# A change to a kernel

A Trainium2 kernel in raw Bass. Each change is traced through the code before it is run; then its result is given, and at the end why.

## The inputs

From the reference program:

~~~python
D_MODEL = 1024
BATCH = 1
SEQ = 512
DEPTH = 1
C_CONV = 512
CONV_WIDTH = 31
RW_HEADS = 8
RW_HEAD_DIM = 64
RW_WIDTH = RW_HEADS * RW_HEAD_DIM
LORA_W = 32
LORA_A = 32
LORA_G = 96
N_BRANCH = 2
PK_HEADS = 8
PK_DIM = 256
PK_HALF = PK_DIM // 2
N_KEYS = 128
N_EXPERTS = N_KEYS * N_KEYS
PK_TOPK = 16
EXPERT_BLOCK = 128
NORM_EPS = 1e-6
LN_EPS = 1e-5
GN_EPS = 64e-5
COL_CONV = 2 * C_CONV
COL_RKV = 3 * RW_WIDTH
COL_LORA = LORA_W + LORA_A + LORA_G
COL_GATE = N_BRANCH * D_MODEL
D_IN = COL_CONV + COL_RKV + COL_LORA + COL_GATE
kernel_name = 'hybrid_conv_rwkv7_peer_block'
_drawn_inputs = setup_inputs
def setup_inputs(seed: int = 0) -> dict:
    key = jax.random.key(seed)
    ks = jax.random.split(key, 40)
    f32 = jnp.float32
    L = DEPTH
    def nrm(k, shape, std):
        return jax.random.normal(k, shape, f32) * std
    def ones_noise(k, shape, base=1.0):
        return base + 0.05 * jax.random.normal(k, shape, f32)
    return {
        'x': jax.random.normal(ks[0], (BATCH, SEQ, D_MODEL), f32),
        'norm_mix_g': ones_noise(ks[1], (L, D_MODEL)),
        'w_in': nrm(ks[2], (L, D_MODEL, D_IN), D_MODEL ** -0.5),
        'conv_dw': nrm(ks[3], (L, CONV_WIDTH, C_CONV), CONV_WIDTH ** -0.5),
        'conv_dw_b': nrm(ks[4], (L, C_CONV), 0.02),
        'conv_ln_g': ones_noise(ks[5], (L, C_CONV)),
        'conv_ln_b': nrm(ks[6], (L, C_CONV), 0.02),
        'conv_pw': nrm(ks[7], (L, C_CONV, D_MODEL), C_CONV ** -0.5),
        'conv_pw_b': nrm(ks[8], (L, D_MODEL), 0.02),
        'rw_mu': jax.random.uniform(ks[9], (L, COL_RKV + COL_LORA), f32),
        'rw_w0': jax.random.uniform(ks[10], (L, RW_WIDTH), f32, -5.0, -1.0),
        'rw_w2': nrm(ks[11], (L, LORA_W, RW_WIDTH), 0.3 * LORA_W ** -0.5),
        'rw_a0': nrm(ks[12], (L, RW_WIDTH), 0.1),
        'rw_a2': nrm(ks[13], (L, LORA_A, RW_WIDTH), LORA_A ** -0.5),
        'rw_g2': nrm(ks[14], (L, LORA_G, RW_WIDTH), LORA_G ** -0.5),
        'rw_k_k': ones_noise(ks[15], (L, RW_WIDTH), 0.85),
        'rw_k_a': ones_noise(ks[16], (L, RW_WIDTH)),
        'rw_r_k': nrm(ks[17], (L, RW_HEADS, RW_HEAD_DIM), 0.1),
        'rw_gn_g': ones_noise(ks[18], (L, RW_WIDTH)),
        'rw_gn_b': nrm(ks[19], (L, RW_WIDTH), 0.02),
        'rw_w_o': nrm(ks[20], (L, RW_WIDTH, D_MODEL), RW_WIDTH ** -0.5),
        'w_out': nrm(ks[21], (L, D_MODEL, D_MODEL), D_MODEL ** -0.5),
        'norm_ffn_g': ones_noise(ks[22], (L, D_MODEL)),
        'peer_wq': nrm(ks[23], (L, D_MODEL, PK_HEADS * PK_DIM), D_MODEL ** -0.5),
        'peer_keys': nrm(ks[24], (L, PK_HEADS, 2, N_KEYS, PK_HALF), PK_HALF ** -0.5),
        'peer_u': nrm(ks[25], (L, N_EXPERTS, D_MODEL), D_MODEL ** -0.5),
        'peer_v': nrm(ks[26], (L, N_EXPERTS, D_MODEL), 0.25),
        'norm_f_g': ones_noise(ks[27], (D_MODEL,)),
    }
def setup_inputs(seed=0):
    import zlib
    import numpy as np
    out = dict(_drawn_inputs(seed))
    spreads = {}
    factors = {'conv_dw_b': 3.136,
     'conv_ln_b': 4.842,
     'conv_pw_b': 3.677,
     'rw_w2': 5.589,
     'rw_a0': 3.529,
     'rw_k_k': 12.095,
     'rw_gn_g': 3.119,
     'rw_gn_b': 15.329,
     'conv_ln_g': 3.101,
     'norm_ffn_g': 3.207}
    for name, (base, spread) in spreads.items():
        noise = np.random.default_rng([zlib.crc32(name.encode()), seed]).standard_normal(out[name].shape)
        drawn = base * np.exp(spread * noise) if base else spread * noise
        out[name] = __import__('jax').numpy.asarray(drawn.astype(out[name].dtype))
    for name, factor in factors.items():
        out[name] = (out[name] * factor).astype(out[name].dtype)
    return out
~~~

## The kernel

This version passes the check below. Parts that the changes do not touch are left out, as marked.

~~~python
from contextlib import ExitStack
import numpy as np
import concourse.bass as bass
from concourse import mybir
F32 = mybir.dt.float32
F32R = mybir.dt.float32r
U32 = mybir.dt.uint32
U16 = mybir.dt.uint16
ALU = mybir.AluOpType
ACT = mybir.ActivationFunctionType
AX = mybir.AxisListType
P = 128
D, T = 1024, 512
DC = D // P
CB = 512 // P
TAPS = 31
HEADS, HD = 8, 64
# ... lines 18 to 24 left out
S_STRICT, S_INCL, S_E1, S_E1TI, S_E2, S_E4, S_E8, S_E16, S_E32, S_ID = range(10)
NSMALL = 10
VEC = [("gmix", DC), ("dw", CB * TAPS), ("dwb", CB), ("lng", CB), ("lnb", CB), ("pwb", DC), ("mu", 12),
       ("mua", 1), ("mub", 1), ("w0", CB), ("a0", CB), ("kk", CB), ("ka", CB), ("rk", CB), ("gng", CB),
# ... lines 29 to 56 left out
def build(nc, xT, consts, smalls, sels, reset, vecs, wlora, wall, w2a2, g2, keysT, uT, u_tab, v_tab, gfrow,
# ... lines 58 to 84 left out
    hH = at("hH", 93, [P, DC, T], F32R)
    hL = at("hL", 109, [P, DC, T], F32R)
# ... lines 87 to 111 left out
    lt, nn = pair("lt", 0, [P, HEADS, HD]), pair("nn", 2, [P, HEADS, HD])
    ws = pair("ws", 0, [P, HEADS, 2 * HD])
    xx, nt = pair("xx", 4, [P, HEADS, HD]), pair("nt", 6, [P, HEADS, HD])
# ... lines 115 to 201 left out
    def small(i):
        return sml[:, i, :].unsqueeze(1).unsqueeze(1).broadcast_to([P, 2, CB, HD])
    def heads(a):
        return a.rearrange("p (q c) n -> p q c n", q=2)
# ... lines 206 to 232 left out
    with ExitStack() as ctx:
        def sem(name):
            return ctx.enter_context(nc.semaphore(name))
        units = [ctx.enter_context(nc.psum_tensor(f"unit{i}", [P, 2, 512], F32)) for i in range(4)]
        bank = [units[i // 2][:, i % 2, :] for i in range(8)]
        filled = [sem(f"bank{i}_filled") for i in range(8)]
        taken = [sem(f"bank{i}_taken") for i in range(8)]
# ... lines 240 to 246 left out
        wh_ready, wl_ready = sem("wh_ready"), sem("wl_ready")
        wloh_ready, wlol_ready = sem("wloh_ready"), sem("wlol_ready")
        dve_order, pool_order = sem("dve_order"), sem("pool_order")
        h_new, h_high, h_split = sem("h_new"), sem("h_high"), sem("h_split")
        sq_ready = sem("sq_ready")
        xg_high, xg_split = sem("xg_high"), sem("xg_split")
        zero_ready = sem("zero_ready")
        lerp_part, lora_part, lora_ready = (sem(n) for n in [
            "lerp_part", "lora_part", "lora_ready"])
        kk_squared, kk_root, knorm_ready = sem("kk_squared"), sem("kk_root"), sem("knorm_ready")
        cum_ready, exps_ready, affine_ready, rr_ready = (sem(n) for n in [
            "cum_ready", "exps_ready", "affine_ready", "rr_ready"])
        rk_ready, feats_ready, bonus_ready = (sem(n) for n in [
            "rk_ready", "feats_ready", "bonus_ready"])
        ysq_ready, gdev_ready, o_high, o_ready = (sem(n) for n in ["ysq_ready", "gdev_ready", "o_high", "o_ready"])
        conv_out, cy_sq, cdev_ready, cy_scaled, cy_act, cy_swish, cy_high, cy_ready = (sem(n) for n in [
            "conv_out", "cy_sq", "cdev_ready", "cy_scaled", "cy_act", "cy_swish", "cy_high", "cy_ready"])
        gate_stored = [sem(f"gate{i}_stored") for i in range(2)]
        gate_loaded = [sem(f"gate{i}_loaded") for i in range(2)]
        mixed, mix_high = sem("mixed"), sem("mix_high")
        mix_ready, xr_loaded = sem("mix_ready"), sem("xr_loaded")
        best_sub, best_exp, oh2_ready, batch_begun = (sem(n) for n in [
            "best_sub", "best_exp", "oh2_ready", "batch_begun"])
        g_stored = [sem(f"g{i}_stored") for i in range(2)]
        ee_picked, ee_ready = sem("ee_picked"), sem("ee_ready")
        rh_ready, wmm_done, wst_ready = sem("rh_ready"), sem("wmm_done"), sem("wst_ready")
        wst_stored = [sem(f"wst{i}_stored") for i in range(2)]
        u_loaded = [sem(f"u{i}_loaded") for i in range(G)]
# ... lines 275 to 292 left out
        def wait_filled(eng, name):
            eng.wait_ge(filled[turn[name][0]], turn[name][1])
        def wait_taken(eng, name):
            eng.wait_ge(taken[turn[name][0]], turn[name][2])
        def fill_sem(name):
            return filled[turn[name][0]]
        def take_sem(name):
            return taken[turn[name][0]]
        def ps(name):
            return bank[turn[name][0]]
# ... lines 303 to 305 left out
        def _(pe):
            def begin(name, b):
                if takes[b]:
                    pe.wait_ge(taken[b], takes[b])
                fills[b] += 1
                takes[b] += 1
                turn[name] = (b, fills[b], takes[b])
                return bank[b]
# ... lines 314 to 334 left out
            def high_then_low(o, n, xH, xL, k0, k1, parts=None):
                for k in range(k0, k1):
                    if k == 0:
                        pe.wait_ge(wh_ready, n + 1)
                    if k == 2 * DC:
                        pe.wait_ge(wl_ready, n + 1)
                    c = k // 2 if k < 2 * DC else k - 2 * DC
                    if parts is not None and k < 2 * DC and k % 2 == 0:
                        pe.wait_ge(parts, c + 1)
                    w = wH if k < 2 * DC else wL
                    x = xL if k < 2 * DC and k % 2 else xH
                    last = mm(o[:, :], w[:, n % WSPL, c, :], x[:, c, :], k == 0, k == 3 * DC - 1)
                return last
            def project(name, b, n, xH, xL, parts=None):
                o = begin(name, b)
                high_then_low(o, n, xH, xL, 0, 3 * DC, parts).then_inc(fill_sem(name), 1)
            def mean_square(name, b, total, nth):
# ... lines 352 to 363 stand in the diff
            pe.wait_ge(s_cst, 80)
            mean_square("ms1", 0, rs, 0)
            pe.wait_ge(wlol_ready, 1)
            for name, b, lo, n in (("lora_a", 1, 0, LW + LA), ("lora_b", 2, LW + LA, LG)):
                o = begin(name, b)
                for c in range(DC):
                    pe.wait_ge(h_split, c + 1)
                    last = mm3(o[0:n, :], wloH[:, c, lo:lo + n], wloL[:, c, lo:lo + n], hH[:, c, :], hL[:, c, :],
                               c == 0, c == DC - 1)
                last.then_inc(fill_sem(name), 1)
            def key_norms():
# ... lines 375 to 380 left out
                last.then_inc(fill_sem("knorm"), 1)
# ... lines 382 to 387 left out
            def low_rank(t):
# ... lines 389 to 393 left out
                last_w.then_inc(fill_sem(f"zw{t}"), 1)
                last_a.then_inc(fill_sem(f"za{t}"), 1)
            def norm_back(t):
                u = begin_unit(f"knb{t}")
                pe.wait_ge(knorm_ready, 1)
                to_channels(u[:, 0, :], knorm[:, t, :]).then_inc(fill_sem(f"knb{t}"), 1)
            def products(t, which):
                f = {"n": nkt, "b": bh, "k": kh, "r": r_in[:, :, tile(t)]}
                names = ((("M", "n", "b"), ("MT", "b", "n")), (("ak", "k", "n"), ("rb", "b", "r")),
                         (("rq", "k", "r"),))[which]
                u = begin_unit(*[f"{name}{t}" for name, _, _ in names], *([f"rk{t}"] if which == 2 else []))
                pe.wait_ge(feats_ready, t + 1)
                for k, (name, l, r) in enumerate(names):
# ... lines 407 to 410 left out
                    last.then_inc(fill_sem(f"{name}{t}"), 1)
                if which == 2:
                    for k in range(2):
                        last = mm(u[:, k, 256:512], C(C_HEAD1), pk[:, 2 * k:2 * k + 2, :])
                    last.then_inc(fill_sem(f"rk{t}"), 1)
            def token_major(t):
                pe.wait_ge(feats_ready, t + 1)
                for parts in ((("nktT", nkt), ("vT", v_in[:, :, tile(t)])), (("beT", be), ("keT", ke))):
                    u = begin_unit(*[f"{name}{t}" for name, _ in parts])
                    for k, (name, src) in enumerate(parts):
                        for i in range(CB):
                            last = pe.transpose(u[:, k, i * P:(i + 1) * P], src[:, i, :], C(C_ID))
                        last.then_inc(fill_sem(f"{name}{t}"), 1)
# ... lines 424 to 428 left out
            def masked_value(a, b):
                u = begin_unit(f"MV{a}", f"MV{b}")
                for k, t in enumerate((a, b)):
                    wait_taken(pe, f"vT{t}")
                    wait_taken(pe, f"ak{t}")
                    by_head(u[:, k, :], mak[t % 2], v_tok[t % 2]).then_inc(fill_sem(f"MV{t}"), 1)
            def blocks_of(u, k, hp, to, l, l_at, r, r_at):
                i, o, s = to[hp]
                assert l_at[hp][1] == r_at[hp][1] == i
                cols = slice(256 * k + HD * (s % 4), 256 * k + HD * (s % 4) + HD)
                return mm(u[half(o), s // 4, cols], l[half(i), l_at[hp][2], :], r[half(i), r_at[hp][2], :])
            def level_x(lv, a, b):
                u = begin_unit(f"X{lv}_{a}", f"X{lv}_{b}")
                to = LAID_X[lv]
                for k, t in enumerate((a, b)):
                    if lv:
                        wait_taken(pe, f"N{lv - 1}_{t}")
                    else:
                        wait_taken(pe, f"rk{t}")
                    for hp in in_turn(to):
                        last = blocks_of(u, k, hp, to, lt[t % 2], PLAIN, nn[t % 2], LAID_N[lv - 1] if lv else PLAIN)
                last.then_inc(fill_sem(f"X{lv}_{a}"), 2)
            def level_n(lv, a, b):
                x_at, nt_at = LAID_X[lv], LAID_NT[lv - 1] if lv else PLAIN
                if lv == 4:
                    u = begin_unit(f"NT4_{a}", f"NT4_{b}")
                    for k, t in enumerate((a, b)):
                        wait_taken(pe, f"X4_{t}")
                        wait_taken(pe, f"NT3_{t}")
                        for hp in in_turn(LAID_NT[4]):
                            last = blocks_of(u, k, hp, LAID_NT[4], xx[t % 2], x_at, nt[t % 2], nt_at)
                    last.then_inc(fill_sem(f"NT4_{a}"), 2)
                    return
                if lv == 0:
                    u = begin_unit(f"N0_{a}", f"N0_{b}")
                    for k, t in enumerate((a, b)):
                        wait_taken(pe, f"X0_{t}")
                        for hp in in_turn(LAID_N[0]):
                            last = blocks_of(u, k, hp, LAID_N[0], nt[t % 2], PLAIN, xx[t % 2], x_at)
                    last.then_inc(fill_sem(f"N0_{a}"), 2)
                    u = begin_unit(f"NT0_{a}", f"NT0_{b}")
                    for k, t in enumerate((a, b)):
                        for hp in in_turn(LAID_NT[0]):
                            last = blocks_of(u, k, hp, LAID_NT[0], xx[t % 2], x_at, nt[t % 2], PLAIN)
                    last.then_inc(fill_sem(f"NT0_{a}"), 2)
                    return
                for t in (a, b):
# ... lines 476 to 478 left out
                    for hp in in_turn(LAID_N[lv]):
                        blocks_of(u, 0, hp, LAID_N[lv], nt[t % 2], nt_at, xx[t % 2], x_at)
                    for hp in in_turn(LAID_NT[lv]):
                        last = blocks_of(u, 1, hp, LAID_NT[lv], xx[t % 2], x_at, nt[t % 2], nt_at)
                    last.then_inc(fill_sem(f"N{lv}_{t}"), 2)
            def solved(t):
# ... lines 485 to 488 left out
                for k in range(2):
                    for hd in range(4):
                        for p in range(2):
                            last = mm(u[half(p), k, hd * P:(hd + 1) * P],
                                      nt[t % 2][half(p), LAID_NT[4][4 * k + hd, p][2], :],
                                      nm[t % 2][half(p), 4 * k + hd, :])
                last.then_inc(fill_sem(f"WS{t}"), 1)
            def transfer(t):
                s = t % 2
                u = begin_unit(f"at{t}", f"rt{t}")
                wait_taken(pe, f"WS{t}")
                wait_taken(pe, f"beT{t}")
                wait_taken(pe, f"rb{t}")
                for i in range(CB):
                    for p, q in ((0, 0), (1, 1), (0, 1), (1, 0)):
                        hd = q * CB + i
                        last = mm(u[half(q), p, i * P:(i + 1) * P], ws[s][half(p), hd, 0:HD], bm[s][half(p), hd, :])
                last.then_inc(fill_sem(f"at{t}"), 2)
            def inputs(t):
                s = t % 2
                u = begin_unit(f"B{t}", f"Y{t}")
                wait_taken(pe, f"keT{t}")
                wait_taken(pe, f"rq{t}")
                for i in range(CB):
                    for n in range(4):
                        for p, q in ((0, 0), (1, 1), (0, 1), (1, 0)):
                            hd = q * CB + i
                            o = u[half(q), p, 256 * (n % 2) + i * HD:256 * (n % 2) + (i + 1) * HD]
                            l, r = ((ke_tok[s][half(p), hd, :], v_tok[s][half(p), hd, :]),
                                    (v_tok[s][half(p), hd, :], mrk[s][half(p), hd, :]),
                                    (bm[s][half(p), hd, 0:HD], ws[s][half(p), hd, HD:]),
                                    (ws[s][half(p), hd, HD:], bm[s][half(p), hd, HD:]))[n]
                            last = mm(o, l, r, i == 0 and n == 0, i == CB - 1 and n == 3)
                last.then_inc(fill_sem(f"B{t}"), 2)
# ... lines 523 to 528 left out
            def chain(c):
# ... lines 530 to 536 left out
                last.then_inc(fill_sem(f"CH{c}"), 1)
            def state_out(t):
# ... lines 539 to 549 left out
                last.then_inc(fill_sem(f"SR{t}"), 1)
            def centre(t):
                u = begin_unit(f"gc{t}")
                wait_taken(pe, f"SR{t}")
                mm(u[:, 0, :], C(C_CENTER), yt[:, :, tile(t)]).then_inc(fill_sem(f"gc{t}"), 1)
            def group_square(t):
# ... lines 556 to 559 left out
                last.then_inc(fill_sem(f"gv{t}"), 1)
            def group_back(t):
# ... lines 562 to 566 left out
                last.then_inc(fill_sem(f"gr{t}"), 2)
            def conv_mean():
# ... lines 569 to 572 left out
                last.then_inc(fill_sem("cmean"), 1)
            def conv_square():
# ... lines 575 to 580 left out
                last.then_inc(fill_sem("cvar"), 1)
            def conv_back():
# ... lines 583 to 586 left out
                last.then_inc(fill_sem("cdev"), 1)
            units_free()
            pe.wait_ge(s_small, 32)
            for n in range(W_CONV):
                if n == 5:
                    key_norms()
                elif n == 6:
                    pe.wait_ge(lora_ready, 2)
                    low_rank(0)
                elif n == 7:
                    norm_back(0)
                whole(n)
            for k in range(3):
                products(0, k)
            first_half(12)
            low_rank(1)
            second_half(12)
# ... lines 604 to 612 stand in the diff
                level_x(lv, a, b)
                first_half(n)
                level_n(lv, a, b)
                for step, t in beside:
                    step(t)
                second_half(n)
            level(0, 15, 0, 1, [(low_rank, 2)])
            level(1, 16, 0, 1, [(norm_back, 2)])
            level(2, 17, 0, 1)
            level(3, 18, 0, 1)
# ... lines 623 to 634 stand in the diff
            chain(2)
            products(2, 1)
            first_half(21)
            chain(3)
            products(2, 2)
            state_out(1)
            norm_back(3)
            second_half(21)
            token_major(2)
            whole(22)
            whole(23)
            for k in range(3):
                products(3, k)
            whole(24)
            token_major(3)
            masked_value(2, 3)
            level(0, 25, 2, 3, [(centre, 0)])
            level(1, 26, 2, 3, [(group_square, 0), (centre, 1)])
            level(2, 27, 2, 3, [(group_back, 0), (group_square, 1)])
            level(3, 28, 2, 3, [(group_back, 1)])
            level(4, 29, 2, 3)
# ... lines 656 to 671 stand in the diff
            state_out(3)
            conv_square()
            group_square(2)
            centre(3)
            second_half(32)
            conv_back()
            group_back(2)
            group_square(3)
            first_half(33)
            group_back(3)
            second_half(33)
            whole(34)
            whole(35)
            units_free()
            for d in range(DC):
                n = W_P + d
                pe.wait_ge(wh_ready, n + 1)
                for name, b, c0, xH, xL, ready, per in ((f"pw{d}", 2 * (d % 2), 0, cyH, cyL, cy_ready, 1),
                                                        (f"wo{d}", 2 * (d % 2) + 1, CB, oH, oL, o_ready, 0)):
                    o = begin(name, b)
# ... lines 692 to 699 left out
                    last.then_inc(fill_sem(name), 1)
            for d in range(DC):
                project(f"wout{d}", 4 + d % 2, W_OUT + d, mixH, mixL, None if d else mix_ready)
            def key_scores(m):
                o = begin(f"sc{m}", 1 + m % 2)
# ... lines 705 to 708 left out
                last.then_inc(fill_sem(f"sc{m}"), 1)
# ... lines 710 to 716 left out
            o = begin("rt", 5)
            for t in range(TT):
                last = mm(o[:, t:t + 1], rs2[:, tile(t)], C(C_ID)[:, 0:1], t == 0, t == TT - 1)
            last.then_inc(fill_sem("rt"), 1)
            pe.wait_ge(ident_ready, 1)
            pe.wait_ge(h_split, 2 * DC)
            for k in range(2):
                o = begin(f"ht{k}", 6 + k)
# ... lines 725 to 728 left out
                last.then_inc(fill_sem(f"ht{k}"), 1)
            for k in range(2):
                o = begin(f"xs{k}", 3 * k)
                for c in range(DC // 2):
                    last = pe.transpose(o[:, c * P:(c + 1) * P], x1[:, 4 * k + c, TD:], C(C_ID))
                last.then_inc(fill_sem(f"xs{k}"), 1)
            def scores(n, s, quarter=None):
                for k in range(3 * DC) if quarter is None else range(6 * quarter, 6 * quarter + 6):
# ... lines 737 to 744 left out
                    last = mm(bank[4 + s][:, 0:TD], u[:, s, c, :], x[:, c, 0:TD], k == 0, k == 3 * DC - 1)
# ... lines 746 to 752 left out
            def across(name, b, src):
                o = begin(name, b)
                for t in range(DT):
                    last = pe.transpose(o[:, tile(t)], src(t), C(C_ID))
                last.then_inc(fill_sem(name), 1)
# ... lines 758 to 769 left out
            with pe.Fori(0, WI) as i:
                for j in range(4):
                    for b in range(4):
# ... lines 773 to 776 left out
                        o = bank[6 + b % 2]
# ... lines 778 to 909 left out
        def _(act):
# ... lines 911 to 940 left out
            for c in range(DC):
                act.wait_ge(h_new, c + 1)
                fn(hH[:, c, :], h[:, c, :], ACT.Copy).then_inc(h_high, 1)
# ... lines 944 to 951 left out
            def decay_and_a(t):
                if t:
                    act.wait_ge(feats_ready, t)
                for name, dst, col in (("zw", ld, "w0"), ("za", aa, "a0")):
                    wait_filled(act, f"{name}{t}")
                    for i in range(CB):
                        last = fn(dst[:, i, :], pu(f"{name}{t}")[:, name == "za", i * P:(i + 1) * P], ACT.Sigmoid,
                                  bias=vc(col, i))
                    last.then_inc(take_sem(f"{name}{t}"), 1)
                for i in range(CB):
                    fn(kn[:, i, :], k_in[:, i, tile(t)], ACT.Copy, scale=vc("kk", i))
                wait_taken(act, f"za{t}")
                for i in range(CB):
                    last = fn(k2[:, i, :], aa[:, i, :], ACT.Identity, scale=vc("ka", i), bias=omka[:, i:i + 1])
                last.then_inc(affine_ready, 1)
            def r_scaled(t):
                if t:
                    wait_filled(act, f"rk{t - 1}")
                for i in range(CB):
                    last = fn(pk[:, i, :], r_in[:, i, tile(t)], ACT.Copy, scale=vc("rk", i))
                last.then_inc(rr_ready, 1)
            def exps(t):
                act.wait_ge(cum_ready, t + 1)
                fn(em[:, :, :], cum[:, :, :], ACT.Exp, scale=DECAY)
                fn(ep[:, :, :], cum[:, :, :], ACT.Exp, scale=-DECAY)
                fn(ld[:, :, :], ld[:, :, :], ACT.Exp, scale=-DECAY).then_inc(exps_ready, 1)
            for n in range(W_CONV):
# ... lines 979 to 986 left out
                elif n == 5:
                    wait_taken(act, "knorm")
                    fn(knorm[:, :, :], knorm[:, :, :], ACT.Sqrt).then_inc(kk_root, 1)
                elif n == 6:
                    decay_and_a(0)
                elif n == 7:
                    exps(0)
                elif n == 8:
                    wait_taken(act, "w7")
                    r_scaled(0)
            def after_fill(n):
                wait_filled(act, f"w{n}")
                if n >= W_GATE:
                    k = n - W_GATE
                    if k >= 2:
                        act.wait_ge(gate_stored[k % 2], 16 * (k // 2))
                    fn(gst[:, k % 2, :], ps(f"w{n}")[:, :], ACT.Sigmoid).then_inc(take_sem(f"w{n}"), 1)
                elif n % 2 == 0:
                    if n > W_CONV:
                        wait_taken(act, f"w{n - 1}")
                    fn(sgb[:, :], ps(f"w{n}")[:, :], ACT.Sigmoid).then_inc(take_sem(f"w{n}"), 1)
                split_h(n + 2)
            def token_copies(t):
                s = t % 2
                for k, (name, dst) in enumerate((("nktT", nm[s][:, :, 0:HD]), ("vT", v_tok[s][:, :, :]),
                                                 ("beT", bm[s][:, :, 0:HD]), ("keT", ke_tok[s][:, :, :]))):
                    wait_filled(act, f"{name}{t}")
                    fn(heads(dst), pu(f"{name}{t}")[:, k % 2, :].rearrange("p (c q n) -> p q c n", q=2, n=HD),
# ... lines 1015 to 1020 left out
            def inverse_copies(lv, a, b):
                for i, t in enumerate((a, b)):
                    for k, (name, dst) in enumerate((("N", nn), ("NT", nt))):
# ... lines 1024 to 1034 left out
            def input_copies(t):
# ... lines 1036 to 1038 left out
                wait_taken(act, f"rk{t}")
                fn(by_chunk(yt, t), pu(f"Y{t}")[:, :, 256:].rearrange("p q (c n) -> p q c n", n=CHUNK),
                   ACT.Copy).then_inc(take_sem(f"Y{t}"), 1)
            def bonus_shift(t):
                wait_taken(act, f"rk{t}")
# ... lines 1044 to 1048 left out
                if t:
                    wait_filled(act, f"gv{t - 1}")
                src = pu(f"gc{t}")[:, 0, :].rearrange("p (c n) -> p c n", n=P)
                fn(gsq[:, :, :], src, ACT.Square).then_inc(ysq_ready, 1)
                fn(yt[:, :, tile(t)], src, ACT.Copy).then_inc(take_sem(f"gc{t}"), 1)
            def group_root(t):
                wait_filled(act, f"gv{t}")
                fn(gdev[:, t, :], pu(f"gv{t}")[:, 0, 0:HEADS], ACT.Sqrt, bias=vc("eps", 2), scale=1.0 / HD).then_inc(
                    take_sem(f"gv{t}"), 1)
            def o_split(t):
                wait_taken(act, f"gg{t}")
# ... lines 1060 to 1067 stand in the diff
            token_copies(1)
            value_copies(0, 1)
            inverse_copies(0, 0, 1)
            decay_and_a(2)
            after_fill(15)
            inverse_copies(1, 0, 1)
            r_scaled(2)
            after_fill(16)
            inverse_copies(2, 0, 1)
            exps(2)
            after_fill(17)
            inverse_copies(3, 0, 1)
            bonus_shift(0)
            after_fill(18)
            inverse_copies(4, 0, 1)
            bonus_shift(1)
# ... lines 1084 to 1092 stand in the diff
            after_fill(21)
            token_copies(2)
            after_fill(22)
            after_fill(23)
            after_fill(24)
            token_copies(3)
            value_copies(2, 3)
            inverse_copies(0, 2, 3)
            centred(0)
            after_fill(25)
            inverse_copies(1, 2, 3)
# ... lines 1104 to 1162 left out
            for m in range(2 * PKH):
# ... lines 1164 to 1171 left out
                elif 2 <= m < DC + 2:
# ... lines 1173 to 1190 left out
            def gelu(n, s):
                act.wait_ge(scores_done, n + 1)
                fn(ge[:, s, :], bank[4 + s][:, 0:TD], ACT.Gelu).then_inc(gelu_ready, 1)
# ... lines 1194 to 1230 left out
            def w_batches(i, j):
                for b in range(4):
                    act.wait_ge(wmm_done, 4 + 16 * i + 4 * j + b + 1)
                    o = 4 * (4 * (j % 2) + b)
                    fn(wst[:, j // 2, :, o:o + 4].rearrange("p e t -> p t e"),
                       bank[6 + b % 2][:, :].rearrange("p (t e) -> p t e", t=4), ACT.Copy).then_inc(wst_ready, 1)
# ... lines 1237 to 1299 left out
        def _(dve):
            count = [0]
            def tick(ins):
                count[0] += 1
                ins.then_inc(dve_order, 1)
                return count[0]
# ... lines 1306 to 1332 left out
            for c in range(DC + 1):
                if c < DC:
                    stt(h[:, c, :], xin[:, c, :], vc("gmix", c), rs[:, :], ALU.mult, ALU.mult).then_inc(h_new, 1)
                if c:
                    dve.wait_ge(h_high, c)
                    tt(hL[:, c - 1, :], h[:, c - 1, :], hH[:, c - 1, :], ALU.subtract).then_inc(h_split, 1)
# ... lines 1339 to 1346 left out
                wait_taken(dve, f"zw{t}")
                if t:
                    dve.wait_ge(exps_ready, t)
                tick(dve.tensor_tensor_scan(flat(cum[:, :, :]), rst[:, :], flat(ld[:, :, :]), 0.0, ALU.mult, ALU.add))
                after()
                tt(ld[:, :, :], cum[:, :, :], ld[:, :, :], ALU.subtract).then_inc(cum_ready, 1)
                dve.wait_ge(affine_ready, t + 1)
                tick(tt(k2[:, :, :], k_in[:, :, tile(t)], k2[:, :, :], ALU.mult))
            def key_unit(t):
                dve.wait_ge(affine_ready, t + 1)
# ... lines 1357 to 1363 stand in the diff
                wait_taken(dve, f"knb{t}")
                b_ = tick(stt(flat(bh[:, :, :]), flat(kn[:, :, :]), -1.0, flat(aa[:, :, :]), ALU.mult, ALU.mult))
                dve.wait_ge(rr_ready, t + 1)
                after(a)
                tt(pk[:, :, :], pk[:, :, :], k2[:, :, :], ALU.mult).then_inc(rk_ready, 1)
                dve.wait_ge(exps_ready, t + 1)
                e_ = tick(dve.tensor_copy(pend[:, t], ep[:, :, CHUNK - 1::CHUNK]))
                k_ = tick(tt(kh[:, :, :], k2[:, :, :], em[:, :, :], ALU.mult))
# ... lines 1372 to 1377 stand in the diff
                    return a[:, :, :].rearrange("p c (q n) -> p c q n", n=CHUNK)
                tick(tt(chunks(ke), chunks(kh), ends, ALU.mult))
                after(b_)
                tick(tt(chunks(be), chunks(bh), ends, ALU.mult))
                dve.wait_ge(rk_ready, t + 1)
                tt(r_in[:, :, tile(t)], r_in[:, :, tile(t)], ep[:, :, :], ALU.mult).then_inc(feats_ready, 1)
            def flat(a):
                return a.rearrange("p a b -> p (a b)")
            for n in range(W_CONV):
                dst = {"k": k_in, "r": r_in, "v": v_in}[KRV[n // CB]]
# ... lines 1388 to 1393 left out
                elif n == 5:
                    dve.wait_ge(kk_root, 1)
                    dve.reciprocal(flat(knorm[:, :, :]), flat(knorm[:, :, :])).then_inc(knorm_ready, 1)
                elif n == 7:
                    features_a(0)
                    key_unit(0)
                elif n == 9:
                    features_b(0)
# ... lines 1402 to 1405 left out
            def taps(k):
                for i, j in tap_order[done_taps[0]:done_taps[0] + k]:
                    done_taps[0] += 1
                    if j == 0:
                        wait_taken(dve, f"w{W_CONV + 2 * i + 1}")
                        ins = tsc(cy[:, i, :], glu[:, i, 0:T], vc("dw", i * TAPS), vc("dwb", i), ALU.mult, ALU.add)
                    else:
                        after(last_tap[i])
                        ins = stt(cy[:, i, :], glu[:, i, j:j + T], vc("dw", i * TAPS + j), cy[:, i, :],
                                  ALU.mult, ALU.add)
                    if j < TAPS - 1:
                        last_tap[i] = tick(ins)
                    else:
                        ins.then_inc(conv_out, 1)
            def after_fill(n):
                if n < W_GATE and n % 2:
                    i = (n - W_CONV) // 2
                    wait_taken(dve, f"w{n - 1}")
                    wait_filled(dve, f"w{n}")
                    tt(glu[:, i, TAPS - 1:], ps(f"w{n}")[:, :], sgb[:, :], ALU.mult).then_inc(take_sem(f"w{n}"), 1)
                split_l(n + 2)
            def part(name, k):
                return pu(name)[:, :, 256 * k:256 * k + 256].rearrange("p q (c n) -> p q c n", n=HD)
            def masks(t, which):
                s = t % 2
                if which == 0:
                    wait_filled(dve, f"MT{t}")
# ... lines 1433 to 1445 stand in the diff
                        tt(heads(dst), part(f"{name}{t}", k), small(m), ALU.mult).then_inc(take_sem(f"{name}{t}"), 1)
                else:
                    wait_filled(dve, f"rk{t}")
                    tt(heads(mrk[s][:, :, :]), part(f"rq{t}", 0), small(S_INCL), ALU.mult).then_inc(
                        take_sem(f"rq{t}"), 1)
                    tt(bonus[:, :, tile(t)].rearrange("p (q c) n -> p q c n", q=2),
                       pu(f"rk{t}")[:, :, 256:].rearrange("p q (c n) -> p q c n", n=P),
                       v_in[:, :, tile(t)].rearrange("p (q c) n -> p q c n", q=2), ALU.mult).then_inc(
                           take_sem(f"rk{t}"), 1)
            def level(lv, a, b):
                for k, t in enumerate((a, b)):
                    name = f"X{lv}_{t}"
                    wait_filled(dve, name)
                    tt(heads(xx[t % 2][:, :, :]), part(name, k),
                       small((S_E2, S_E4, S_E8, S_E16, S_E32)[lv]), ALU.mult).then_inc(take_sem(name), 1)
            def ends_diagonal(t):
                wait_filled(dve, f"NT4_{t}")
                return tick(tt(trans[t % 2][:, :, :, :], small(S_ID),
# ... lines 1464 to 1472 left out
            def chained(c):
                t, p = c // 2, c % 2
                wait_filled(dve, f"CH{c}")
                wait_taken(dve, f"B{t}")
                if c >= 4:
                    wait_filled(dve, f"SR{(c - 3) // 2}")
                tt(flat(state[(c + 1) % 4][:, :, :]), pu(f"CH{c}")[:, 0, 0:256], flat(bst[t % 2][:, p, :, :]),
                   ALU.add).then_inc(take_sem(f"CH{c}"), 1)
# ... lines 1481 to 1492 left out
            def group_out(t):
                wait_taken(dve, f"gc{t}")
                wait_filled(dve, f"gr{t}")
                for i in range(CB):
                    ins = stt(yt[:, i, tile(t)], yt[:, i, tile(t)], vc("gng", i), pu(f"gr{t}")[:, 0, i * P:(i + 1) * P],
                              ALU.mult, ALU.mult)
                ins.then_inc(take_sem(f"gr{t}"), 1)
                dve.wait_ge(bonus_ready, t + 1)
                wait_taken(dve, f"gr{t}")
                tick(tt(yt[:, :, tile(t)], yt[:, :, tile(t)], bonus[:, :, tile(t)], ALU.add))
                after()
                wait_filled(dve, f"gg{t}")
                tt(yt[:, :, tile(t)], yt[:, :, tile(t)], pu(f"gg{t}")[:, 1, :].rearrange("p (c n) -> p c n", n=P),
                   ALU.mult).then_inc(take_sem(f"gg{t}"), 1)
            def o_low(t):
# ... lines 1508 to 1523 stand in the diff
            level(1, 0, 1)
            after_fill(15)
            taps(10)
            level(2, 0, 1)
            key_unit(2)
            features_a(2)
            after_fill(16)
            taps(8)
# ... lines 1532 to 1538 stand in the diff
            marks = [ends_diagonal(t) for t in range(2)]
            after_fill(19)
# ... lines 1541 to 1563 stand in the diff
            level(0, 2, 3)
            taps(12)
            level(1, 2, 3)
            after_fill(25)
            taps(10)
            level(2, 2, 3)
# ... lines 1570 to 1593 stand in the diff
            wait_filled(dve, "cmean")
            for i in range(CB):
                last = tt(cy[:, i, :], cy[:, i, :], pu("cmean")[:, 0, :], ALU.subtract)
            last.then_inc(take_sem("cmean"), 1)
            after_fill(31)
            chained(6)
            state_added(3)
            wait_taken(dve, "cvar")
            dve.reciprocal(cdev[:, :], cdev[:, :]).then_inc(cdev_ready, 1)
            group_inverse(2)
# ... lines 1604 to 1610 left out
            group_out(2)
# ... lines 1612 to 1615 left out
            group_out(3)
# ... lines 1617 to 1846 left out
            dve.wait_ge(gf_loaded, 16)
            for n, t in enumerate((DT, *range(DT))):
                dve.wait_ge(rooted, n + 1)
                dve.reciprocal(rsf[:, t:t + 1], rsf[:, t:t + 1]).then_inc(inverted, 1)
                dve.wait_ge(inverted, n + 1)
                src = accs[:, :] if t == DT else acc[t][:, :, :].rearrange("p a b -> p (a b)")
                stt(yo[:, t, :], src, rsf[:, t:t + 1], gfb[:, :], ALU.mult, ALU.mult).then_inc(y_ready, 1)
        @block.gpsimd
        def _(pool):
            def store_gate(n):
                k = n - W_GATE
# ... lines 1858 to 1875 stand in the diff
            wait_taken(pool, f"wout{DC - 1}")
            pool.dma_start(keys[:, :, :], keysT).then_inc(s_keys, 16)
            for m in range(2 * PKH - 2):
                n = W_Q + m + 2
                pool.wait_ge(wh_ready, n + 1)
                pool.wait_ge(wl_ready, n)
                pool.tensor_tensor(wL[:, n % WSPL, :, :], wraw[:, n % WRAW, :, :], wH[:, n % WSPL, :, :],
                                   ALU.subtract).then_inc(wl_ready, 1)
                if 2 <= m < DC + 2:
                    pool.wait_ge(h_high, DC + m - 1)
                    pool.tensor_tensor(h2L[:, m - 2, :], h2f[:, m - 2, :], h2H[:, m - 2, :],
# ... lines 1887 to 1932 left out
def constants():
# ... lines 1934 to 1948 left out
    s[S_E1TI] = s[S_E1][:HD].T[np.arange(P) % HD] + s[S_ID]
# ... lines 1950 to 1957 left out
def kernel(x, norm_mix_g, w_in, conv_dw, conv_dw_b, conv_ln_g, conv_ln_b, conv_pw, conv_pw_b,
# ... lines 1959 to 1984 left out
    cols = {"gmix": columns(norm_mix_g[0]), "dw": dw, "dwb": columns(conv_dw_b[0]), "lng": columns(conv_ln_g[0]),
            "lnb": columns(conv_ln_b[0]), "pwb": columns(conv_pw_b[0]), "mu": columns(mu_krv),
            "mua": pad(mu[1536:1600]), "mub": pad(mu[1600:1696]), "w0": columns(rw_w0[0]), "a0": columns(rw_a0[0]),
            "kk": columns(rw_k_k[0]), "ka": columns(rw_k_a[0]), "rk": columns(np.asarray(rw_r_k)[0].reshape(-1)),
# ... lines 1989 to 2020 left out
~~~

## The check

Each version is built for the chip and then run in the instruction-level simulator with its race detector on. The run must end, and the outputs must be finite and agree with the reference within bounds. A version can fail by a data race, a semaphore race, a deadlock, NaN or inf, wrong values, a read of memory that it has not written, or a refusal by the build. The simulator fills memory that was never written with NaN and refuses most reads of bytes that still belong to an earlier tile.

## Change 1, to the kernel above

~~~diff
--- before.py
+++ after.py
@@ -352,12 +352,15 @@
                 o = begin(name, b)
                 pe.wait_ge(sum_grown, (nth + 1) * DC)
                 mm(o[:, :], C(C_M1024), total[:, :]).then_inc(filled[b], 1)
+            def piece(n, k0, k1):
+                o = begin(f"w{n}", 6 + n % 2) if k0 == 0 else bank[6 + n % 2]
+                last = high_then_low(o, n, hH, hL, k0, k1)
+                if k1 == 3 * DC:
+                    last.then_inc(fill_sem(f"w{n}"), 1)
             def first_half(n):
-                o = begin(f"w{n}", 6 + n % 2)
-                high_then_low(o, n, hH, hL, 0, 12)
+                piece(n, 0, 12)
             def second_half(n):
-                o = bank[6 + n % 2]
-                high_then_low(o, n, hH, hL, 12, 3 * DC).then_inc(fill_sem(f"w{n}"), 1)
+                piece(n, 12, 3 * DC)
             def whole(n):
                 first_half(n)
                 second_half(n)
@@ -604,9 +607,10 @@
             norm_back(1)
             token_major(0)
             whole(13)
-            whole(14)
+            piece(14, 0, 18)
             for k in range(3):
                 products(1, k)
+            piece(14, 18, 24)
             token_major(1)
             masked_value(0, 1)
             def level(lv, n, a, b, beside=()):
@@ -623,12 +627,14 @@
             level(4, 19, 0, 1)
             solved(0)
             solved(1)
+            first_half(20)
+            transfer(0)
+            inputs(0)
+            piece(20, 12, 18)
+            transfer(1)
+            inputs(1)
             low_rank(3)
-            first_half(20)
-            for t in range(2):
-                transfer(t)
-                inputs(t)
-            second_half(20)
+            piece(20, 18, 24)
             chain(1)
             state_out(0)
             products(2, 0)
@@ -656,16 +662,18 @@
             solved(2)
             solved(3)
             first_half(30)
-            for t in (2, 3):
-                transfer(t)
-                inputs(t)
-            second_half(30)
+            transfer(2)
+            inputs(2)
+            piece(30, 12, 18)
+            transfer(3)
+            inputs(3)
+            piece(30, 18, 24)
             chain(4)
             first_half(31)
             chain(5)
             state_out(2)
+            second_half(31)
             conv_mean()
-            second_half(31)
             chain(6)
             centre(2)
             first_half(32)
@@ -1060,8 +1068,8 @@
                 fn(oH[:, :, tile(t)], yt[:, :, tile(t)], ACT.Copy).then_inc(o_high, 1)
             decay_and_a(1)
             r_scaled(1)
+            exps(1)
             after_fill(12)
-            exps(1)
             token_copies(0)
             after_fill(13)
             after_fill(14)
@@ -1084,9 +1092,9 @@
             after_fill(19)
             solved_copy(0)
             solved_copy(1)
-            decay_and_a(3)
             input_copies(0)
             input_copies(1)
+            decay_and_a(3)
             after_fill(20)
             r_scaled(3)
             exps(3)
@@ -1357,7 +1365,7 @@
                 wait_filled(dve, f"knb{t}")
                 stt(flat(kn[:, :, :]), flat(kn[:, :, :]), -1.0, pu(f"knb{t}")[:, 0, :], ALU.mult, ALU.mult).then_inc(
                     take_sem(f"knb{t}"), 1)
-            def features_b(t):
+            def features_b(t, beside=None):
                 a = count[0]
                 if t:
                     wait_filled(dve, f"keT{t - 1}")
@@ -1372,6 +1380,8 @@
                 after(b_)
                 b_ = tick(tt(bh[:, :, :], bh[:, :, :], em[:, :, :], ALU.mult))
                 tick(tt(nkt[:, :, :], kn[:, :, :], ld[:, :, :], ALU.mult))
+                if beside:
+                    beside()
                 after(k_)
                 ends = pend[:, t].unsqueeze(3).broadcast_to([P, CB, 2, CHUNK])
                 def chunks(a):
@@ -1433,13 +1443,14 @@
                     tt(heads(nn[s][:, :, :]), part(f"M{t}", 0), small(S_E1), ALU.mult).then_inc(take_sem(f"M{t}"), 1)
                     tt(heads(lt[s][:, :, :]), part(f"MT{t}", 1), small(S_STRICT), ALU.mult).then_inc(
                         take_sem(f"MT{t}"), 1)
+                elif which == 1:
                     wait_taken(dve, f"M{t}")
                     tick(tt(heads(nn[s][:, :, :]), heads(nn[s][:, :, :]), small(S_ID), ALU.add))
                     wait_taken(dve, f"MT{t}")
                     tick(tt(heads(lt[s][:, :, :]), heads(lt[s][:, :, :]), small(S_ID), ALU.add))
                     after()
                     tick(tt(heads(nt[s][:, :, :]), heads(lt[s][:, :, :]), small(S_E1TI), ALU.mult))
-                elif which == 1:
+                elif which == 2:
                     wait_filled(dve, f"rb{t}")
                     for k, (name, dst, m) in enumerate((("ak", mak[s][:, :, :], S_STRICT),
                                                         ("rb", bm[s][:, :, HD:], S_INCL))):
@@ -1508,16 +1519,18 @@
                 dve.wait_ge(o_high, t + 1)
                 tt(oL[:, :, tile(t)], yt[:, :, tile(t)], oH[:, :, tile(t)], ALU.subtract).then_inc(o_ready, 1)
             dve.wait_ge(zero_ready, 1)
-            for k in range(3):
+            for k in range(4):
                 masks(0, k)
             features_a(1)
+            key_unit(1)
             after_fill(12)
-            key_unit(1)
             features_b(1)
             after_fill(13)
-            taps(4)
-            for k in range(3):
+            taps(2)
+            for k in (0, 2, 3):
                 masks(1, k)
+            masks(1, 1)
+            taps(2)
             after_fill(14)
             level(0, 0, 1)
             taps(11)
@@ -1532,7 +1545,6 @@
             level(3, 0, 1)
             after_fill(17)
             features_b(2)
-            taps(5)
             level(4, 0, 1)
             after_fill(18)
             taps(8)
@@ -1541,23 +1553,24 @@
             taps(4)
             transfers(0, marks[0])
             transfers(1, marks[1])
+            taps(8)
             chained(1)
             state_added(0)
             masks(2, 0)
+            masks(2, 1)
             chained(2)
-            masks(2, 1)
+            masks(2, 2)
             chained(3)
-            masks(2, 2)
+            masks(2, 3)
             state_added(1)
             after_fill(20)
             key_unit(3)
             features_a(3)
-            features_b(3)
-            after_fill(21)
+            features_b(3, lambda: after_fill(21))
             taps(6)
             after_fill(22)
             taps(4)
-            for k in range(3):
+            for k in (0, 2, 3, 1):
                 masks(3, k)
             after_fill(23)
             after_fill(24)
@@ -1570,24 +1583,25 @@
             group_inverse(0)
             after_fill(26)
             taps(10)
+            group_out(0)
             level(3, 2, 3)
-            group_out(0)
             group_inverse(1)
             after_fill(27)
             taps(7)
+            group_out(1)
             level(4, 2, 3)
-            group_out(1)
             o_low(0)
             after_fill(28)
             marks = [ends_diagonal(t) for t in (2, 3)]
             taps(6)
             after_fill(29)
-            taps(8)
+            taps(2)
             transfers(2, marks[0])
             transfers(3, marks[1])
             o_low(1)
+            taps(7)
+            chained(4)
             taps(CB * TAPS)
-            chained(4)
             after_fill(30)
             chained(5)
             state_added(2)
@@ -1858,18 +1872,23 @@
                 wait_taken(pool, f"w{n}")
                 pool.dma_start(gate_dram[k], gst[:, k % 2, :]).then_inc(gate_stored[k % 2], 16)
             def load_gates(d):
-                if d >= 2:
+                if d < 2:
+                    for i in range(2):
+                        pool.wait_ge(gate_stored[i], 16 * (d + 1))
+                else:
                     wait_taken(pool, f"pw{d - 2}")
                     wait_taken(pool, f"wo{d - 2}")
                 pool.dma_start(sga[:, d % 2, :], gate_dram[2 * d]).then_inc(gate_loaded[d % 2], 16)
                 pool.dma_start(sgw[:, d % 2, :], gate_dram[2 * d + 1]).then_inc(gate_loaded[d % 2], 16)
             for n in range(W_GATE, W_P):
                 store_gate(n)
+                if n == 31:
+                    wait_filled(pool, "CH5")
+                    load_gates(0)
+                    load_gates(1)
             for i in range(2):
                 pool.wait_ge(gate_stored[i], 16 * 8)
             wait_taken(pool, "SR3")
-            load_gates(0)
-            load_gates(1)
             pool.dma_start(x1[:, :, :], xT).then_inc(xr_loaded, 16)
             for d in range(2, DC):
                 load_gates(d)
~~~

### Trace

1. The diff in order.
 - PE `piece(n,k0,k1)`: projections on bank 6/7 split at k = 12 and 18. Used for w14, w20 and w30, and behind `first_half`/`second_half`.
 - PE: products(1,k) go inside w14. transfer/inputs interleave with w20 and w30, and low_rank(3) moves after inputs(1).
 - PE: second_half(31) goes before conv_mean.
 - ACT: exps(1) before after_fill(12); input_copies(0), (1) before decay_and_a(3).
 - DVE `features_b(t, beside)`: optional call after the nkt product.
 - DVE `masks`: the old stage 0 is cut in two. Stage 1 now adds S_ID to nn and lt and forms nt; the old stages 1 and 2 become 2 and 3.
 - DVE schedule: masks(0, 0..3); key_unit(1) earlier; masks(1) in the order 0, 2, 3, 1; masks(2) in 0..3; masks(3) in 0, 2, 3, 1; taps, group_out and chained(4) moved.
 - Pool: load_gates(0), (1) move to just after store_gate(31), with gate_stored waits and `wait_filled(pool, "CH5")`.

2. Piece. For w14, piece(14,0,18) begins bank 6 and runs k = 0..17; k = 16 is 2*DC, so it waits wl_ready 15. piece(14,18,24) reuses bank[6] and increments the fill once at k1 = 24. For w20 the ranges are 0-12, 12-18, 18-24, with one begin and one increment. The start flag is at k = 0 and the end flag at k = 23. No other printed step begins bank 6 in between, since the products use units. The accumulation is intact.

3. Does w14 wait for DVE work that waits on w14? wl_ready 15 comes from split_l(14), called in after_fill(12), as `split_l(n + 2)` shows. after_fill(12) follows features_a(1) and key_unit(1). key_unit(1) waits for knb1, which PE issues before w13. No cycle appears.

4. exps(1) on ACT waits cum_ready 2 from features_a(1). features_a(1) needs zw1 taken, and ACT gave that in decay_and_a(1). w12 is then taken after exps(1), and features_a(1) does not need w12. This closes.

5. input_copies(0), (1) before decay_and_a(3): they wait for B and Y, which PE fills before low_rank(3), and for rk0 and rk1, taken long before. decay_and_a(3) waits feats_ready 3, from features_b(2). No wait points backwards.

6. features_b(3, beside): after_fill(21) is past W_GATE, so only split_l(23) runs. It may tick, but `after(k_)` and `after(b_)` name explicit counts. The wait before the ends product still covers its operands.

7. Now masks, old order for t = 1. Stage 0 wrote nn[1] and lt[1] from M1 and MT1, added S_ID to both in place, then formed nt[1]. Old stage 1 took ak and rb; old stage 2 took rq and finally rk1. Every write of nn and lt therefore preceded the rk1 increment on the DVE queue.

8. The reader is PE level_x at lv = 0: `else: wait_taken(pe, f"rk{t}")`, then `blocks_of(u, k, hp, to, lt[t % 2], PLAIN, nn[t % 2], ...)`. Its only printed wait for lt and nn is rk taken.

9. New order for t = 0: masks(0, 0), (0, 1), (0, 2), (0, 3). The identity adds come before rk0's take, so X0_0 reads finished data.

10. New order for t = 1: `for k in (0, 2, 3): masks(1, k)` then `masks(1, 1)`. Stage 3 ends with `take_sem(f"rk{t}")`. Only afterwards does DVE run `tick(tt(heads(nn[s][:, :, :]), heads(nn[s][:, :, :]), small(S_ID), ALU.add))` and the same for lt[1]. Those two writes raise dve_order only; level_x waits on no dve_order.

11. Does another PE wait before X0_1 imply masks(1, 1)? PE runs products(1,k), piece(14,18,24), token_major(1), masked_value(0,1), then level(0,15,0,1), whose first call is level_x. piece(14,18,24) already has its weights (step 3). token_major waits feats_ready 2, from features_b(1), before the masks. masked_value waits vT (ACT) and ak1, which stage 2 takes, before stage 1. After masks(1, 1), DVE gives taps(2), split_l(16) and level(0); split_l(16) serves w16, and level(0) waits for X0 itself. first_half(15) comes after level_x.

12. Could begin_unit for X0 imply it? Its body is left out, but it can wait only on takes of earlier tenants. The units' latest tenants before X0 are products, token-major results and MV. Their takes come from ACT copies or mask stages 0, 2 and 3. For tile 1, stage 1 comes after stages 0, 2 and 3 and itself increments no take semaphore, so none of them covers its adds.

13. Could DVE speed save it? After rk1's take, DVE runs two in-place adds over nn[1] and lt[1], each [P, 8, 64]. PE is released by the same rk1 increment, and X0_0 work may run first, but nothing orders X0_1's reads after the adds. The engines have independent streams joined only by semaphores (the Trainium skill, "Trainium Architecture — The Big Picture"). This is a write on DVE beside a read on PE of the same SBUF bytes, and the missing edge exists on every schedule.

14. nt[1] is read in level_n(0), which waits X0_1 taken. DVE level(0) issues that after masks(1, 1), so nt itself is covered. The hole is confined to nn and lt. masks(3, ...) in order 0, 2, 3, 1 repeats it with level_x(0, 2, 3) and nn[1], lt[1]. masks(2) keeps stage 1 ahead of stage 3.

15. Pool loads: load_gates(0) waits 16 and load_gates(1) waits 32 on both gate_stored. By store_gate(31), k = 11, ACT had already waited 16 * 5 = 80 on each slot's semaphore before w30 and w31 were taken, so both waits are met by ordered increments. Where sga and sgw lie is left out, and w31 taken no longer implies conv_mean; whether they overlap glu cannot be settled.

16. The taps moves keep `after(last_tap[i])`. chained(4) before the last taps only releases chain(5) earlier. transfer(1) keeps its waits on WS, beT and rb. These hold.

17. Weighing: the unordered identity adds on nn[1] and lt[1] against PE's X0_1 reads are certain to lack an order and come early, in the first level. A race detector should name this first; wrong values would be the secondary result if PE read L without its identity. The sga placement is only possible and comes later. The forecast is a data race.

Verdict before the run: it fails with a data race (chance of passing: 4 in 100).

### Result

The version failed with a data race.

~~~text
RaceCondition: Single-core race (core 0)
READ(nn1_101) without proper synchronization with prior op WRITE(nn1_101) which is DVE instruction #106, but this READ is only synchronized with DVE instructions through #105.
Prior Instruction I-7786 : DVE TensorTensor wait:S[bank2_taken]>=7 out=[dt.float32@nn1_101_set:[[512, 128], [1, 512]]] in=[dt.float32@nn1_101_set:[[512, 128], [1, 512]], dt.float32@sml_50_set+576:[[640, 128], [0, 2], [0, 4], [1, 64]]] op=AluOpType.add  update:S[dve_order]++1
Current Instruction I-1007 :  PE Matmult wait:S[bank0_taken]>=10 out=[dt.float32@unit1_set+256:[[1024, 64], [1, 64]]] in=[dt.float32@nn1_101_set:[[512, 64], [1, 64]], dt.float32@lt1_99_set:[[512, 64], [1, 64]]] start_tensor_calc=True stop_tensor_calc=True tile_size=(64, 64) tile_position=(0, 0) 
  Fil
~~~

## Trying a fix

Steps 8 to 13 found it, and step 14 its repeat for tile 3. DVE #106 is the S_ID add on nn1_101; the PE read reaches only #105. A repair must place stage 1 before stage 3, whose rk take releases level_x.

~~~diff
--- before.py
+++ after.py
@@ -1528,7 +1528,6 @@
             after_fill(13)
             taps(2)
-            for k in (0, 2, 3):
+            for k in (0, 2, 1, 3):
                 masks(1, k)
-            masks(1, 1)
             taps(2)
             after_fill(14)
@@ -1571,5 +1570,5 @@
             after_fill(22)
             taps(4)
-            for k in (0, 2, 3, 1):
+            for k in (0, 2, 1, 3):
                 masks(3, k)
             after_fill(23)
~~~

The rk1 and rk3 takes now follow the identity adds on nn and lt in DVE order, so the existing waits of level_x cover them. Stage 2 still takes ak and rb early. Stage 1 needs only M and MT, taken in stage 0, so no cycle arises. The remaining risk is a hidden fault: load_gates(0) and load_gates(1) now run earlier, while chained(4) releases CH5 before the last taps, and the placement of sga and sgw is left out. Chance of passing: 82 in 100.

The patched version passed the check.

The run confirms that with stage 1 ahead of stage 3 the race is gone and no other fault shows; the patched version was not run on a chip. The patch cures the fault. It gives up taking rq and rk before the identity adds for tiles 1 and 3; ak and rb stay early. No run tested the `masks(3, k)` hunk alone. The sentence before the patch that a repair must place stage 1 before stage 3 is too strong: an increment on the lt add, for which `level_x` would wait, would order the reads too.

## Why change 1 failed

A take semaphore covers only the writes issued before its increment. Before the change the identity adds sat in the first mask stage, ahead of the rk take, and that order protected them. The rule is in the Trainium skill's architecture page: engines join only through semaphores, and unsynced access to the same memory is a real hazard. A chip could read nn1 or lt1 before or during the add; not run.

The trace in hindsight. The forecast was right. Steps 8 and 10 to 12 decided it, and they hold. Step 14's repeat at tile 3 rests partly on left-out `split_h` and `begin_unit` bodies, which might order it; no run shows it, and the repair covers it anyway by the same stage order. Step 12 also leaned on the unprinted `begin_unit`; the message bears it out. On step 15's doubt about where sga lies: the patched version keeps the early gate loads and passes the check.

To carry over. When work that writes a buffer moves behind an instruction whose increment frees a reader on another engine, list every buffer that the reader relied on that increment for, and check that each last write still precedes it or is covered by another semaphore that the reader waits for, for every tile's call order.
